# A change to a kernel

A Trainium2 kernel in Tile for eight cores. Each change is traced through the code before it is run; then its result is given, and at the end why.

## The inputs

From the reference program:

~~~python
D_MODEL = 1024
BATCH = 1
SEQ = 1024
DEPTH = 2
GRID_W = 64
CTX_LEN = 256
N_MIXERS = 4
EPS = 1e-6
ROPE_THETA = 10000.0
Q_BLOCK = 128
FNET_GROUPS = 8
FNET_GROUP_DIM = D_MODEL // FNET_GROUPS
DIFF_HEAD_DIM = 64
DIFF_HEADS = D_MODEL // (2 * DIFF_HEAD_DIM)
HGRN_EXPAND = 128
HGRN_HEADS = D_MODEL // HGRN_EXPAND
HGRN_HEAD_V = D_MODEL // HGRN_HEADS
HGRN_FORGET_DIM = HGRN_HEADS * HGRN_EXPAND
HGRN_CHUNK = 64
GQA_HEAD_DIM = 128
GQA_Q_HEADS = D_MODEL // GQA_HEAD_DIM
GQA_KV_HEADS = 2
GQA_GROUP = GQA_Q_HEADS // GQA_KV_HEADS
D_FF = -(-8 * D_MODEL // (3 * 256)) * 256
N_FNET_LAYERS = len(range(0, DEPTH, N_MIXERS))
N_DIFF_LAYERS = len(range(1, DEPTH, N_MIXERS))
N_HGRN_LAYERS = len(range(2, DEPTH, N_MIXERS))
N_GQA_LAYERS = len(range(3, DEPTH, N_MIXERS))
kernel_name = 'hybrid_interleaved_dit_trunk'
_drawn_inputs = setup_float32
def setup_float32(seed: int = 0) -> dict:
    key = jax.random.key(0)
    ks = iter(jax.random.split(key, 32))
    D = D_MODEL
    def nrm(shape, scale):
        return jax.random.normal(next(ks), shape, jnp.float32) * scale
    def gain(shape):
        return 1.0 + nrm(shape, 0.05)
    return {
        'x': nrm((BATCH, SEQ, D), 1.0),
        'c': nrm((BATCH, D), 1.0),
        'ctx': nrm((BATCH, CTX_LEN, D), 1.0),
        'c_ctx': nrm((D,), 1.0),
        'w_ada': nrm((DEPTH, D, 6 * D), 0.5 * D ** -0.5),
        'b_ada': nrm((DEPTH, 6 * D), 0.02),
        'norm_gain': gain((DEPTH, 2, D)),
        'ffn_w_in': nrm((DEPTH, D, 2 * D_FF), D ** -0.5),
        'ffn_w_out': nrm((DEPTH, D_FF, D), D_FF ** -0.5),
        'fnet_w_out': nrm((N_FNET_LAYERS, D, D), D ** -0.5),
        'fnet_b_out': nrm((N_FNET_LAYERS, D), 0.02),
        'diff_w_in': nrm((N_DIFF_LAYERS, D, 3 * D), D ** -0.5),
        'diff_q_gain': gain((N_DIFF_LAYERS, 2, DIFF_HEAD_DIM)),
        'diff_k_gain': gain((N_DIFF_LAYERS, 2, DIFF_HEAD_DIM)),
        'diff_lambda': nrm((N_DIFF_LAYERS, 4, DIFF_HEAD_DIM), 0.1),
        'diff_subln_gain': gain((N_DIFF_LAYERS, 2 * DIFF_HEAD_DIM)),
        'diff_w_out': nrm((N_DIFF_LAYERS, D, D), D ** -0.5),
        'hgrn_w_in': nrm((N_HGRN_LAYERS, D, 5 * D), D ** -0.5),
        'hgrn_lower_bound': nrm((2, DEPTH, HGRN_FORGET_DIM), 1.0),
        'hgrn_norm_gain': gain((N_HGRN_LAYERS, HGRN_HEAD_V)),
        'hgrn_w_out': nrm((N_HGRN_LAYERS, D, D), D ** -0.5),
        'gqa_w_in': nrm((N_GQA_LAYERS, D, (GQA_Q_HEADS + 2 * GQA_KV_HEADS) * GQA_HEAD_DIM), D ** -0.5),
        'gqa_q_gain': gain((N_GQA_LAYERS, GQA_HEAD_DIM)),
        'gqa_k_gain': gain((N_GQA_LAYERS, GQA_HEAD_DIM)),
        'gqa_w_out': nrm((N_GQA_LAYERS, D, D), D ** -0.5),
    }
def setup_float32(seed=0):
    import zlib
    import numpy as np
    out = dict(_drawn_inputs(seed))
    spreads = {}
    factors = {'fnet_b_out': 8.0,
     'diff_q_gain': 8.0,
     'diff_k_gain': 8.0,
     'diff_lambda': 4.231,
     'diff_subln_gain': 5.649}
    for name, (base, spread) in spreads.items():
        noise = np.random.default_rng([zlib.crc32(name.encode()), seed]).standard_normal(out[name].shape)
        drawn = base * np.exp(spread * noise) if base else spread * noise
        out[name] = __import__('jax').numpy.asarray(drawn.astype(out[name].dtype))
    for name, factor in factors.items():
        out[name] = (out[name] * factor).astype(out[name].dtype)
    return out
def setup_inputs():
    return {k: jnp.asarray(v).astype(jnp.bfloat16) for k, v in setup_float32(0).items()}
~~~

## The kernel

This version passes the check below.

~~~python
import math
from contextlib import ExitStack
import numpy as np
import concourse.bass as bass
from concourse import mybir
BF = mybir.dt.bfloat16
F16 = mybir.dt.float16
F32 = mybir.dt.float32
ACTF = mybir.ActivationFunctionType
ALU = mybir.AluOpType
AX = mybir.AxisListType
GROUPS = [list(range(8))]
WARM = (10, 8, 8, 6, 0)
D = 1024
FF = 2816
EPS = 1e-6
LAM_INIT = 0.8 - 0.6 * math.exp(-0.3)
CORES = ("core_a", "core_b", "hbm")
TD = mybir.DependencyInfo(mybir.DependencyClass.Sync, mybir.DependencyReason.DATA)
def input_shard_spec():
    return {}
def _dft_tables():
    n = np.arange(512)[:, None]
    r = np.arange(256)[None]
    ae = 2 * np.pi * ((n * 2 * r) % 1024) / 1024
    ao = 2 * np.pi * ((n * (2 * r + 1)) % 1024) / 1024
    ce, se, co, so = np.cos(ae), np.sin(ae), np.cos(ao), np.sin(ao)
    se[:, 0] = np.where(np.arange(512) % 2 == 0, 1.0, -1.0)
    t = np.concatenate([ce, se, co, so], 1).reshape(4, 128, 1024).transpose(1, 0, 2)
    return np.ascontiguousarray(t.reshape(128, -1)).astype(np.float16)
def _const16():
    c = np.arange(128)
    a = 2 * np.pi * ((c[:, None] * c[None]) % 128) / 128
    perm = np.zeros((128, 128))
    perm[c, (c // 64) * 64 + (c % 64 + 32) % 64] = 1.0
    blk = (c[:, None] // 64 == c[None] // 64).astype(float)
    sel = np.zeros((128, 256))
    sel[c, 96 + c // 4] = 1.0
    t = np.stack([np.cos(a), np.sin(a), -np.sin(a), np.eye(128), perm, blk, sel[:, :128], sel[:, 128:]], 1)
    return np.ascontiguousarray(t.reshape(128, -1)).astype(np.float16)
def _rope_tables():
    tok = np.arange(1024).reshape(8, 2, 64).transpose(1, 0, 2).reshape(-1)
    f = 10000.0 ** (-np.arange(16) / 16.0)
    ang = np.concatenate([(tok // 64)[:, None] * f, (tok % 64)[:, None] * f], 1)
    cos, sin = np.cos(ang), np.sin(ang)
    d = np.arange(128) % 64
    C = cos[:, d % 32].T
    S = sin[:, d % 32].T * np.where(d < 32, -1.0, 1.0)[:, None]
    return np.concatenate([C, S], 1).astype(np.float16)
def kernel(tc, ins, outs):
    nc = tc.nc
    pid = nc.partition_id()
    V, S, PE, GP = nc.vector, nc.scalar, nc.tensor, nc.gpsimd
    dft_d = nc.inline_tensor(_dft_tables(), name="dft_tab")
    c16_d = nc.inline_tensor(_const16(), name="c16_tab")
    rope_d = nc.inline_tensor(_rope_tables(), name="rope_tab")
    es = ExitStack()
    with es:
        es.enter_context(tc.manual_schedule())
        P = es.enter_context(tc.tile_pool(name="persist", bufs=1))
        ring = es.enter_context(tc.tile_pool(name="ring", bufs=8))
        oring = es.enter_context(tc.tile_pool(name="oring", bufs=11))
        big = []
        hold = [None]
        def wdma(out, in_, lag=3):
            d = nc.sync.dma_start(out=out, in_=in_)
            if len(big) >= lag:
                tc.add_manual_dep(d.ins, big[-lag].ins.name, TD, reason="queue depth")
            if hold[0] is not None:
                tc.add_manual_dep(d.ins, hold[0].ins.name, TD, reason="exchange first")
            big.append(d)
            return d
        def rtile(shape, dt=BF):
            return ring.tile(shape, dt, name="rw", tag="rw")
        def load_cols(src, c0, n, dyn=False, lag=3, mid=None):
            w = rtile([128, 8, n])
            s = src.rearrange("(k p) f -> p k f", p=128)
            for h in range(2):
                if h == 1 and mid is not None:
                    mid()
                wdma(w[:, 4 * h:4 * h + 4, :], s[:, 4 * h:4 * h + 4, bass.ds(c0, n) if dyn else slice(c0, c0 + n)], lag)
            return w
        def a2a(dst, src, pat):
            with tc.collective(replica_groups=GROUPS, shared_outs=[dst], sems=1) as cc:
                (recv,) = cc.sems
                inc = cc.remote_dma_broadcast_einops(dst, src, remote_sem=recv, rearrange=pat)
                cc.wait_inc(recv, inc, acquire=[dst])
        def ag(dst, src, pat="R p f -> S p R f"):
            with tc.collective(replica_groups=GROUPS, shared_outs=[dst], sems=1) as cc:
                (recv,) = cc.sems
                inc = cc.remote_dma_broadcast_einops(dst, src, remote_sem=recv, repeat=pat)
                cc.wait_inc(recv, inc, acquire=[dst])
        WK = es.enter_context(tc.tile_pool(name="work", bufs=1))
        XO = es.enter_context(ExitStack())
        xown = XO.enter_context(tc.tile_pool(name="xo", bufs=1)).tile([128, D], BF, name="xown")
        nc.sync.dma_start(out=xown[:], in_=ins["x"][0][bass.ds(pid * 128, 128), :])
        cstat = XO.enter_context(tc.tile_pool(name="xc", bufs=1)).tile([128, 256], BF, name="cstat")
        nc.sync.dma_start(out=cstat[:], in_=ins["ctx"][0][bass.ds(pid * 32, 32), :].rearrange("t (q c) -> (t q) c", q=4))
        rows = P.tile([71, 128], BF, name="rows")
        def row(r0, n, src):
            nc.sync.dma_start(out=rows[r0:r0 + n, :], in_=src)
        c16 = P.tile([128, 8, 128], F16, name="c16")
        Cc, Sc, nSc, ident, perm, blk = (c16[:, i, :] for i in range(6))
        eps = P.tile([128, 1], F32, name="eps")
        V.memset(eps[:], EPS)
        identb = P.tile([128, 128], BF, name="identb")
        onesb = P.tile([128, 128], BF, name="onesb")
        V.memset(onesb[:], 1.0)
        blkb = P.tile([128, 128], BF, name="blkb")
        ones = P.tile([128, 128], F16, name="ones")
        V.memset(ones[:], 1.0)
        dmy = P.tile([128, 1], F32, name="dmy")
        def preload(func):
            S.activation(dmy[:], eps[:], func)
        vecs = P.tile([128, 71], F32, name="vecs")
        mods = [P.tile([128, 48, 2], F32, name=f"mods{i}") for i in range(2)]
        xT = P.tile([128, 8, 160], F32, name="xT")
        cond = P.tile([128, 8, 2], F16, name="cond")
        HALF = ((0, 64), (64, 160))
        psF = es.enter_context(ExitStack())
        PSB = [psF.enter_context(tc.psum_pool(name="psF", bufs=1)), 5]
        def mm():
            return PSB[0].tile([128, 512], F32, name="mm", tag="mm" if len(PSB) == 2 else "st", bufs=PSB[1])
        def tpt(dt):
            return PSB[0].tile([128, 2048 // mybir.dt.size(dt)], dt, name="tp", tag="tp", bufs=2)
        def sst():
            return PSB[0].tile([128, 512], F32, name="ssp", tag="ssp", bufs=1)
        def ada(i, w, t0, n, r0):
            ps = mm()
            for t in range(n):
                for k in range(8):
                    PE.matmul(ps[:, 2 * t:2 * t + 2], w[:, k, t * 128:(t + 1) * 128], cond[:, k, :], start=k == 0, stop=k == 7)
            own = P.tile([128, n, 2], F32, name=f"modown{i}{t0}")
            V.tensor_tensor(own[:], ps[:, 0:2 * n].rearrange("p (t w) -> p t w", w=2),
                            vecs[:, r0:r0 + n].unsqueeze(2).broadcast_to([128, n, 2]), op=ALU.add)
            return mods[i][:, t0:t0 + 8 * n, :].rearrange("p (r t) w -> p r (t w)", r=8), own[:].rearrange("p t w -> p (t w)")
        def scale_of(i, j):
            a = P.tile([128, 8, 2], F32, name=f"a{i}{j}")
            sc = mods[i][:, (3 * j + 1) * 8:(3 * j + 2) * 8, :]
            g = vecs[:, 16 + (2 * i + j) * 8:24 + (2 * i + j) * 8].unsqueeze(2).broadcast_to([128, 8, 2])
            V.scalar_tensor_tensor(a[:], sc, 1.0, g, op0=ALU.add, op1=ALU.mult)
            return a
        def shift_of(i, j):
            return mods[i][:, 3 * j * 8:(3 * j + 1) * 8, :]
        def gate_of(i, j):
            return mods[i][:, (3 * j + 2) * 8:(3 * j + 3) * 8, :]
        def warm(n):
            if n:
                ps = mm()
                for _ in range(n):
                    PE.matmul(ps[:], ident, c16[:, 0:4, :].rearrange("p a b -> p (a b)"), start=True, stop=True)
        class Stat:
            def __init__(self, n):
                self.n, self.ps, self.pend = n, sst(), []
            def push(self, m, xap, nm=1):
                sq = WK.tile([128, 512], BF, name="sq", tag="sq", bufs=4)
                S.activation(sq[:, 0:nm * self.n].rearrange("p (m t) -> p m t", m=nm), xap, ACTF.Square)
                self.pend += [(m + i, sq[:, i * self.n:(i + 1) * self.n]) for i in range(nm)]
            def flush(self, keep=0):
                while len(self.pend) > keep:
                    m, sq = self.pend.pop(0)
                    PE.matmul(self.ps[:, 0:self.n], onesb[:], sq, start=m == 0, stop=m == 7)
            def rstd(self):
                self.flush()
                rs = WK.tile([128, 128], F32, name="nrs", tag="nrs", bufs=2)
                S.activation(rs[:, 0:self.n], self.ps[:, 0:self.n], ACTF.Abs_reciprocal_sqrt, bias=eps[:], scale=1.0 / D)
                return rs
        def premod(xsrc, n, a, g0=0, g1=8, eng=None, xa=None):
            if xa is None:
                xa = WK.tile([128, 8, 96], F32, name="xa", tag="xa", bufs=2)
            eng = eng or V
            eng.tensor_tensor(xa[:, g0:g1, 0:64], xsrc[:, g0:g1, 0:64], a[:, g0:g1, 0:1].broadcast_to([128, g1 - g0, 64]), op=ALU.mult)
            if n > 64:
                eng.tensor_tensor(xa[:, g0:g1, 64:n], xsrc[:, g0:g1, 64:n], a[:, g0:g1, 1:2].broadcast_to([128, g1 - g0, n - 64]), op=ALU.mult)
            return xa
        def modulate(dst, xa, rs, n, sh):
            for h in range(2):
                ms = slice(4 * h, 4 * h + 4)
                end = V.tensor_tensor((dst if sh is None else xa)[:, ms, 0:n], xa[:, ms, 0:n], rs[:, 0:n].unsqueeze(1).broadcast_to([128, 4, n]), op=ALU.mult)
                if sh is None:
                    continue
                V.tensor_tensor(dst[:, ms, 0:64], xa[:, ms, 0:64], sh[:, ms, 0:1].broadcast_to([128, 4, 64]), op=ALU.add)
                if n > 64:
                    V.tensor_tensor(dst[:, ms, 64:n], xa[:, ms, 64:n], sh[:, ms, 1:2].broadcast_to([128, 4, n - 64]), op=ALU.add)
            return end
        def residual(m, hf, ps, gate):
            x = xT[:, m, HALF[hf][0]:HALF[hf][1]]
            V.scalar_tensor_tensor(x[:, 0:64], ps[:, 0:64], gate[:, m, 0:1], x[:, 0:64], op0=ALU.mult, op1=ALU.add)
            if hf == 1:
                V.scalar_tensor_tensor(x[:, 64:96], ps[:, 64:96], gate[:, m, 1:2], x[:, 64:96], op0=ALU.mult, op1=ALU.add)
        hT = P.tile([128, 8, 160], F16, name="hT")
        with tc.tile_pool(name="fnet", bufs=1) as FP:
            xcol = FP.tile([128, 8, 128], BF, name="xcol")
            wdma(xcol[:], ins["x"][0].rearrange("(t p) c -> p t c", p=128)[:, :, bass.ds(pid * 128, 128)], 2)
            nc.sync.dma_start(out=c16[:].rearrange("p a b -> p (a b)"), in_=c16_d[:])
            tab = FP.tile([128, 4, 2, 512], F16, name="tab")
            for q in range(2):
                wdma(tab[:, 2 * q:2 * q + 2].rearrange("p a b c -> p (a b c)"), dft_d[:, q * 2048:(q + 1) * 2048], 2)
            row(0, 8, ins["c"].rearrange("a (k p) -> (a k) p", p=128))
            row(8, 8, ins["c_ctx"].rearrange("(k p) -> k p", p=128))
            row(68, 2, ins["b_ada"][0].rearrange("(t p) -> t p", p=128)[bass.ds(pid, 9), :][::8, :])
            row(70, 1, ins["norm_gain"][0, 0].rearrange("(t p) -> t p", p=128)[bass.ds(pid, 1), :])
            ctxc = FP.tile([128, 2, 128], BF, name="ctxc")
            nc.sync.dma_start(out=ctxc[:], in_=ins["ctx"][0].rearrange("(t p) c -> p t c", p=128)[:, :, bass.ds(pid * 128, 128)])
            wown = FP.tile([128, 8, 2, 128], BF, name="wown")
            wsrc = ins["w_ada"][0].rearrange("(k p) f -> p k f", p=128)
            for j in range(2):
                wdma(wown[:, :, j, :], wsrc[:, :, bass.ds(j * D + pid * 128, 128)])
            ctxown = FP.tile([32, D], BF, name="ctxown")
            rowsb = FP.tile([64, 128], BF, name="rowsb")
            brow = ins["b_ada"].rearrange("i (t p) -> i t p", p=128)
            def small():
                nc.sync.dma_start(out=ctxown[:], in_=ins["ctx"][0][bass.ds(pid * 32, 32), :])
                nc.sync.dma_start(out=rowsb[0:32, :], in_=ins["norm_gain"].rearrange("i j (k p) -> (i j k) p", p=128))
                nc.sync.dma_start(out=rowsb[32:40, :], in_=ins["fnet_b_out"].rearrange("a (k p) -> (a k) p", p=128))
                nc.sync.dma_start(out=rowsb[40:44, :], in_=brow[0][bass.ds(pid * 4 + 16, 4), :])
                nc.sync.dma_start(out=rowsb[44:46, :], in_=brow[1][bass.ds(pid * 2, 2), :])
                nc.sync.dma_start(out=rowsb[46:50, :], in_=brow[1][bass.ds(pid * 4 + 16, 4), :])
            wada0 = load_cols(ins["w_ada"][0], 2 * D + pid * 512, 512, True, mid=small)
            wf = [load_cols(ins["fnet_w_out"][0], 0, 512)]
            u = FP.tile([128, 2, 514], F16, name="u")
            v = FP.tile([128, 2, 514], F16, name="v")
            GP.memset(v[:], 0.0)
            junk = FP.tile([128, D], BF, name="junk")
            ssx = FP.tile([128, 2], F32, name="ssx")
            S.activation(junk[:], xown[:], ACTF.Square, accum_out=ssx[:, 0:1])
            S.activation(junk[:, 0:256], cstat[:], ACTF.Square, accum_out=ssx[:, 1:2])
            preload(ACTF.Abs_reciprocal_sqrt)
            ssall = FP.tile([128, 8, 2], F32, name="ssall")
            ag(ssall[:], ssx[:])
            V.tensor_copy(identb[:], ident)
            sel = FP.tile([128, 224], BF, name="sel")
            V.tensor_copy(sel[:], c16[:, 6:8, :].rearrange("p a b -> p (a b)")[:, 0:224])
            rst = FP.tile([128, 10], F32, name="rst")
            S.activation(rst[:, 0:8], ssall[:, :, 0], ACTF.Abs_reciprocal_sqrt, bias=eps[:], scale=1.0 / D)
            hl = FP.tile([128, 2, 8], BF, name="hl")
            V.tensor_copy(hl[:, 0, :], ssall[:, :, 1])
            V.tensor_tensor(hl[:, 1, :], ssall[:, :, 1], hl[:, 0, :], op=ALU.subtract)
            warm(4)
            cps = sst()
            for j in range(4):
                PE.matmul(cps[:, 0:4].rearrange("p (h t) -> p h t", h=2), sel[:, 96 - 32 * j:224 - 32 * j], hl[:, :, j::4], start=j == 0, stop=j == 3)
            warm(WARM[0] - 6)
            xp = tpt(BF)
            for m in range(8):
                PE.transpose(xp[:, m * 128:(m + 1) * 128], xown[:, m * 128:(m + 1) * 128], identb[:])
            xn = FP.tile([128, 10, 128], F16, name="xn")
            xs = FP.tile([128, 4, 128], F16, name="xs")
            xd = FP.tile([128, 4, 128], F16, name="xd")
            for t in range(4):
                S.activation(xn[:, 4 + t, :], xcol[:, 4 + t, :], ACTF.Copy, scale=rst[:, 4 + t:5 + t])
                V.tensor_scalar(xn[:, t, :], xcol[:, t, :], rst[:, t:t + 1], None, op0=ALU.mult)
            V.tensor_tensor(xs[:], xn[:, 0:4, :], xn[:, 4:8, :], op=ALU.add)
            V.tensor_tensor(xd[:], xn[:, 0:4, :], xn[:, 4:8, :], op=ALU.subtract)
            ch = FP.tile([128, 4], F32, name="ch")
            V.tensor_copy(ch[:], cps[:, 0:4])
            V.tensor_tensor(ch[:, 0:2], ch[:, 0:2], ch[:, 2:4], op=ALU.add)
            S.activation(rst[:, 8:10], ch[:, 0:2], ACTF.Abs_reciprocal_sqrt, bias=eps[:], scale=1.0 / D)
            vp = tpt(BF)
            PE.transpose(vp[:, 0:71], rows[:], identb[0:71, 0:71])
            V.tensor_copy(vecs[:, 0:16], vp[:, 0:16])
            V.tensor_copy(vecs[:, 68:71], vp[:, 68:71])
            preload(ACTF.Silu)
            S.activation(cond[:].rearrange("p k w -> p w k"), vecs[:, 0:16].rearrange("p (w k) -> p w k", w=2), ACTF.Silu)
            S.copy(xT[:, :, 0:128], xp[:].rearrange("p (m t) -> p m t", m=8))
            for t in range(2):
                V.tensor_scalar(xn[:, 8 + t, :], ctxc[:, t, :], rst[:, 8 + t:9 + t], None, op0=ALU.mult)
            pre = FP.tile([128, 3], F32, name="pre")
            V.tensor_scalar(pre[:, 0:1], vecs[:, 69:70], 1.0, None, op0=ALU.add)
            for w, n in ((0, 1024), (1, 256)):
                V.tensor_scalar(pre[:, 1 + w:2 + w], vecs[:, 70:71], 1.0 / math.sqrt(n * 128.0), None, op0=ALU.mult)
            pe_, po_, pc = mm(), mm(), mm()
            for t in range(4):
                PE.matmul(pe_[:], xs[:, t, :], tab[:, t, 0, :], start=t == 0, stop=t == 3)
            for t in range(4):
                PE.matmul(po_[:], xd[:, t, :], tab[:, t, 1, :], start=t == 0, stop=t == 3)
            pown = sst()
            for j in range(2):
                for k in range(8):
                    PE.matmul(pown[:, 2 * j:2 * j + 2], wown[:, k, j, :], cond[:, k, :], start=k == 0, stop=k == 7)
            osh = FP.tile([128, 2], F32, name="osh")
            osc = FP.tile([128, 2], F32, name="osc")
            for w, n in ((0, 1024), (1, 256)):
                V.tensor_scalar(osc[:, w:w + 1], pown[:, 2 + w:3 + w], pre[:, 0:1], pre[:, 1 + w:2 + w], op0=ALU.add, op1=ALU.mult)
                V.tensor_scalar(osh[:, w:w + 1], pown[:, w:w + 1], vecs[:, 68:69], n / math.sqrt(n * 128.0), op0=ALU.add, op1=ALU.mult)
            for t in range(2):
                PE.matmul(pc[:, 0:256], xn[:, 8 + t, :], tab[:, t, 0, ::2], start=t == 0, stop=t == 1)
            for w, n in ((0, 1024), (1, 256)):
                h = n // 2
                sc = osc[:, w:w + 1]
                if w == 0:
                    V.tensor_scalar(u[:, 0, 0:512:2], pe_[:, 0:256], sc, None, op0=ALU.mult)
                    V.tensor_scalar(u[:, 0, 1:512:2], po_[:, 0:256], sc, None, op0=ALU.mult)
                    S.activation(v[:, 0, 2:512:2], pe_[:, 257:512], ACTF.Copy, scale=sc)
                    S.activation(v[:, 0, 1:512:2], po_[:, 256:512], ACTF.Copy, scale=sc)
                    vz = pe_[:, 256:257]
                else:
                    V.tensor_scalar(u[:, 1, 0:h], pc[:, 0:h], sc, None, op0=ALU.mult)
                    S.activation(v[:, 1, 1:h], pc[:, h + 1:2 * h], ACTF.Copy, scale=sc)
                    vz = pc[:, h:h + 1]
                V.tensor_scalar(u[:, w, 0:1], u[:, w, 0:1], osh[:, w:w + 1], None, op0=ALU.add)
                V.tensor_scalar(u[:, w, h:h + 1], vz, sc, None, op0=ALU.mult)
            yA = FP.tile([128, 8, 160], F16, name="yA")
            for w, h in ((0, 512), (1, 128)):
                lo, hi = mm(), mm()
                PE.matmul(lo[:, 0:h], Cc, u[:, w, 0:h], start=True, stop=False)
                PE.matmul(lo[:, 0:h], nSc, v[:, w, 0:h], start=False, stop=True)
                PE.matmul(hi[:, 0:h], Cc, u[:, w, 1:h + 1], start=True, stop=False)
                PE.matmul(hi[:, 0:h], Sc, v[:, w, 1:h + 1], start=False, stop=True)
                a, b = (0, 128) if w == 0 else (128, 160)
                V.tensor_copy(yA[:, 0:4, a:b], lo[:, 0:h].rearrange("p (s t) -> p s t", s=4))
                yw = S.copy(yA[:, 4:8, a:b], hi[:, 0:h][:, ::-1].rearrange("p (s t) -> p s t", s=4))
            vpb = tpt(BF)
            PE.transpose(vpb[:, 0:50], rowsb[0:50, :], identb[0:50, 0:50])
            V.tensor_copy(vecs[:, 16:66], vpb[:, 0:50])
            md, mo = ada(0, wada0, 16, 4, 56)
            warm(WARM[1])
            preload(ACTF.Abs_reciprocal_sqrt)
            V.tensor_copy(blkb[:], blk)
            xp2 = tpt(BF)
            for m in range(8):
                PE.transpose(xp2[:, m * 32:(m + 1) * 32], ctxown[:, m * 128:(m + 1) * 128], identb[0:32, 0:32])
            S.copy(xT[:, :, 128:160], xp2[:, 0:256].rearrange("p (m t) -> p m t", m=8))
            yT = FP.tile([128, 8, 160], F16, name="yT")
            hold[0] = yw
            wf.append(load_cols(ins["fnet_w_out"][0], 512, 512))
            with tc.collective(replica_groups=GROUPS, shared_outs=[md, yT[:]], sems=2) as cc:
                i1 = cc.remote_dma_broadcast_einops(yT[:], yA[:], remote_sem=cc.sems[1], rearrange="R p S f -> S p R f")
                i0 = cc.remote_dma_broadcast_einops(md, mo, remote_sem=cc.sems[0], repeat="R p f -> S p R f")
                cc.wait_inc(cc.sems[0], i0, acquire=[md])
                cc.wait_inc(cc.sems[1], i1, acquire=[yT[:]])
            gb = FP.tile([128, 8, 2], F32, name="gb")
            g01 = gate_of(0, 0)
            V.tensor_tensor(gb[:], g01, vecs[:, 48:56].unsqueeze(2).broadcast_to([128, 8, 2]), op=ALU.mult)
            def add_bias(a, b, w):
                V.tensor_tensor(xT[:, :, a:b], xT[:, :, a:b], gb[:, :, w:w + 1].broadcast_to([128, 8, b - a]), op=ALU.add)
            add_bias(0, 64, 0)
            a02, sh02 = scale_of(0, 1), shift_of(0, 1)
            def wf_half(hf, ms, st):
                a, b = HALF[hf]
                for m in ms:
                    ps = mm()
                    for k in range(8):
                        PE.matmul(ps[:, 0:b - a], wf[m // 4][:, k, (m % 4) * 128:(m % 4 + 1) * 128], yT[:, k, a:b], start=k == 0, stop=k == 7)
                    residual(m, hf, ps, g01)
                    st.push(m, xT[:, m:m + 1, a:b])
                    st.flush(3)
            st = None
            for hf, (a, b) in enumerate(HALF):
                st = Stat(b - a)
                wf_half(hf, range(8), st)
                if hf == 0:
                    add_bias(64, 128, 0)
                    add_bias(128, 160, 1)
                xa = premod(xT[:, :, a:b], b - a, a02)
                rs = st.rstd()
                modulate(hT[:, :, a:b], xa, rs, b - a, sh02)
            preload(ACTF.Silu)
        XO.close()
        psF.close()
        actT = P.tile([128, 22, 160], BF, name="actT")
        def load_in(i, c):
            w = rtile([128, 8, 2, 256])
            wi = ins["ffn_w_in"][i].rearrange("(k p) f -> p k f", p=128)
            for a in range(2):
                wdma(w[:, :, a, :], wi[:, :, a * FF + c * 256:a * FF + (c + 1) * 256])
            return w
        def load_out(i, c):
            w = oring.tile([128, 2, 1024], BF, name="ow", tag="ow")
            wdma(w[:], ins["ffn_w_out"][i].rearrange("(j p) d -> p j d", p=128)[:, 2 * c:2 * c + 2, :])
            return w
        def up_mm(w, h, a, b):
            n = b - a
            pg, pu_ = mm(), mm()
            for ps, g in ((pg, 0), (pu_, 1)):
                for j in range(2):
                    for k in range(8):
                        PE.matmul(ps[:, j * n:(j + 1) * n], w[:, k, g, j * 128:(j + 1) * 128], h[:, k, a:b], start=k == 0, stop=k == 7)
            return pg, pu_
        def up_act(c, pgu, a, b):
            n = b - a
            sl = WK.tile([128, 320], F32, name="sl", tag="sl", bufs=2)
            S.activation(sl[:, 0:2 * n], pgu[0][:, 0:2 * n], ACTF.Silu)
            V.tensor_tensor(actT[:, 2 * c:2 * c + 2, a:b], sl[:, 0:2 * n].rearrange("p (j t) -> p j t", j=2),
                            pgu[1][:, 0:2 * n].rearrange("p (j t) -> p j t", j=2), op=ALU.mult)
        def up(c, w, h, a, b):
            up_act(c, up_mm(w, h, a, b), a, b)
        QP = es.enter_context(ExitStack())
        Q = QP.enter_context(tc.tile_pool(name="qkv", bufs=1, reuse_waits="tile"))
        rope = Q.tile([128, 2, 1024], F16, name="rope")
        rows2 = Q.tile([3, 128], BF, name="rows2")
        lamb = Q.tile([128, 4, 64], BF, name="lamb")
        vec2 = P.tile([128, 3], F32, name="vec2")
        nlam = P.tile([128, 1], F32, name="nlam")
        kz = [P.tile([128, 1280], F16, name=f"kz{c}") for c in range(2)]
        qz = [P.tile([128, 1024], F16, name=f"qz{c}") for c in range(2)]
        va = P.tile([128, 10, 130], BF, name="va")
        for c in range(2):
            oth = slice(64 - 64 * c, 128 - 64 * c)
            GP.memset(kz[c][oth], 1.0)
        GP.memset(va[:, :, 128:129], 1.0)
        mz = [P.tile([128, 128], F16, name=f"mz{i}") for i in range(3)]
        for m_ in mz:
            GP.memset(m_[:], 0.0)
        psG = es.enter_context(ExitStack())
        PSB[1] = 4
        PSB[0] = psG.enter_context(tc.psum_pool(name="psG", bufs=1, reuse_waits="tile"))
        accA = PSB[0].tile([128, 8, 64], F32, name="accA", tag="accA")
        accB = [PSB[0].tile([128, n, 96], F32, name=f"accB{n}", tag=f"accB{n}") for n in (5, 3)]
        def acc(m, hf):
            if hf == 0:
                return accA[:, m, :]
            return accB[0][:, m, :] if m < 5 else accB[1][:, m - 5, :]
        def out_mm(ow, j, m, hf):
            a, b = HALF[hf]
            PE.matmul(acc(m, hf), ow[j // 2][:, j % 2, m * 128:(m + 1) * 128], actT[:, j, a:b], start=False, stop=j == 21 and (m == 7 or (m == 4 and hf == 1)))
        zw = P.tile([128, 128], BF, name="zw")
        GP.memset(zw[:], 0.0)
        zx = P.tile([128, 512], BF, name="zx")
        GP.memset(zx[:], 0.0)
        for a_, n in ((accB[0], 480), (accB[1], 288), (accA, 512)):
            PE.matmul(a_[:].rearrange("p a t -> p (a t)"), zw[:], zx[:, 0:n], start=True, stop=False)
        def out_all(j, hfs=(0, 1)):
            for m in range(8):
                for hf in hfs:
                    out_mm(ow, j, m, hf)
        SPLIT = 9
        win0, ow = [], []
        for c in range(11):
            win0.append(load_in(0, c))
            ow.append(load_out(0, c))
            if c == 7:
                wada1 = load_cols(ins["w_ada"][1], pid * 256, 256, True)
        for i, nm in enumerate(("diff_q_gain", "diff_k_gain")):
            nc.sync.dma_start(out=rows2[i:i + 1, :], in_=ins[nm].rearrange("a c d -> a (c d)"))
        nc.sync.dma_start(out=rows2[2:3, :], in_=ins["diff_subln_gain"][:, :])
        nc.sync.dma_start(out=lamb[:], in_=ins["diff_lambda"].rearrange("a j d -> a (j d)").broadcast_to([128, 256]).rearrange("p (j d) -> p j d", j=4))
        wqkv = rtile([128, 8, 3, 128])
        wsrc = ins["diff_w_in"][0].rearrange("(k p) (s f) -> p k s f", p=128, s=3)
        for i in (1, 0, 2):
            wdma(wqkv[:, :, i, :], wsrc[:, :, i, bass.ds(pid * 128, 128)])
        nc.sync.dma_start(out=rope[:].rearrange("p a b -> p (a b)"), in_=rope_d[:])
        for hf in range(2):
            for c in range(2):
                up(c, win0[c], hT, *HALF[hf])
        for c in range(2, SPLIT):
            up(c, win0[c], hT, 0, 160)
            for j in (2 * c - 4, 2 * c - 3):
                out_all(j)
        g02 = gate_of(0, 1)
        HP = es.enter_context(ExitStack())
        H = HP.enter_context(tc.tile_pool(name="hall", bufs=1, reuse_waits="tile"))
        hh = [H.tile([128, 8, 64], F16, name="hA"), H.tile([128, 8, 96], F16, name="hB")]
        hall = [H.tile([128, 8, 8, 64], F16, name="hallA"), H.tile([128, 8, 8, 96], F16, name="hallB")]
        def out_pe(hf):
            for g0, g1 in (((0, 5), (5, 8)) if hf == 1 else ((0, 8),)):
                for m in range(g0, g1):
                    for j in range(20, 22):
                        out_mm(ow, j, m, hf)
        def out_gate(hf, g0, g1):
            n = g1 - g0
            src = accA[:] if hf == 0 else accB[0 if g0 == 0 else 1][:]
            which = "B" if n == 5 else "A"
            w = HALF[hf][1] - HALF[hf][0]
            tmp = WK.tile([128, 480 if n == 5 else 512], F32, name="rtmp" + which, tag="rtmp" + which, bufs=1)[:, 0:n * w].rearrange("p (m t) -> p m t", m=n)
            V.tensor_tensor(tmp[:, 0:n, 0:64], src[:, :, 0:64], g02[:, g0:g1, 0:1].broadcast_to([128, n, 64]), op=ALU.mult)
            if hf == 1:
                V.tensor_tensor(tmp[:, 0:n, 64:96], src[:, :, 64:96], g02[:, g0:g1, 1:2].broadcast_to([128, n, 32]), op=ALU.mult)
            return tmp
        def out_add(hf, st, g0, g1, tmp):
            a, b = HALF[hf]
            for e0, e1 in (((0, 4), (4, 8)) if hf == 0 else ((g0, g1),)):
                V.tensor_tensor(xT[:, e0:e1, a:b], xT[:, e0:e1, a:b], tmp[:, e0 - g0:e1 - g0, 0:b - a], op=ALU.add)
                st.push(e0, xT[:, e0:e1, a:b], e1 - e0)
                xas[hf] = premod(xT[:, :, a:b], b - a, a11, e0, e1, GP if e0 == 0 else V, xas[hf])
        xas = [None, None]
        ag(*ada(1, wada1, 0, 2, 60))
        a11, sh11 = scale_of(1, 0), shift_of(1, 0)
        up(9, win0[9], hT, *HALF[0])
        for j in (14, 15):
            out_all(j)
        up(9, win0[9], hT, *HALF[1])
        for j in (16, 17):
            out_all(j)
        for hf in range(2):
            up(10, win0[10], hT, *HALF[hf])
        preload(ACTF.Abs_reciprocal_sqrt)
        for j in (18, 19):
            out_all(j, (0,))
        out_pe(0)
        for j in (18, 19):
            out_all(j, (1,))
        out_pe(1)
        sh16 = Q.tile([128, 8, 2], F16, name="sh16")
        V.tensor_copy(sh16[:], sh11)
        sts = [Stat(64), Stat.__new__(Stat)]
        sts[1].n, sts[1].pend = 96, []
        out_add(0, sts[0], 0, 8, out_gate(0, 0, 8))
        rs = sts[0].rstd()
        tmp = out_gate(1, 0, 5)
        modulate(hh[0], xas[0], rs, 64, None)
        bps = mm()
        def bias_mm(i):
            for k in range(8):
                PE.matmul(bps[:, 2 * i:2 * i + 2], wqkv[:, k, i, :], sh16[:, k, :], start=k == 0, stop=k == 7)
        bias_mm(1)
        bias_mm(0)
        warm(WARM[2])
        CC = es.enter_context(ExitStack())
        cc = CC.enter_context(tc.collective(replica_groups=GROUPS, shared_outs=[hall[0][:], hall[1][:]], sems=2))
        hpat = [(hall[hf][:].rearrange("p r k t -> p r (k t)"), hh[hf][:].rearrange("p k t -> p (k t)")) for hf in range(2)]
        inca = cc.remote_dma_broadcast_einops(*hpat[0], remote_sem=cc.sems[0], repeat="R p f -> S p R f")
        out_add(1, sts[1], 0, 5, tmp)
        tmp = out_gate(1, 5, 8)
        out_add(1, sts[1], 5, 8, tmp)
        sts[1].ps = sst()
        rs = sts[1].rstd()
        hold[0] = modulate(hh[1], xas[1], rs, 96, None)
        wada2 = load_cols(ins["w_ada"][1], 2 * D + pid * 512, 512, True)
        bias_mm(2)
        lt = Q.tile([128, 2, 64], F32, name="lt")
        ls = Q.tile([128, 4], F32, name="ls")
        rp2 = mm()
        PE.matmul(rp2[:, 0:3], rows2[:], identb[0:3, 0:3], start=True, stop=True)
        V.tensor_copy(vec2[:], rp2[:, 0:3])
        V.tensor_scalar(vec2[:, 0:1], vec2[:, 0:1], 0.125, None, op0=ALU.mult)
        V.tensor_scalar(vec2[:, 2:3], vec2[:, 2:3], 1.0 - LAM_INIT, None, op0=ALU.mult)
        gq, gk, gsub = (vec2[:, i:i + 1] for i in range(3))
        warm(WARM[3])
        incb = cc.remote_dma_broadcast_einops(*hpat[1], remote_sem=cc.sems[1], repeat="R p f -> S p R f")
        cc.wait_inc(cc.sems[0], inca, acquire=[hall[0][:]])
        cc.wait_inc(cc.sems[1], incb, acquire=[hall[1][:]])
        CC.close()
        V.tensor_tensor(lt[:], lamb[:, 0:4:2, :], lamb[:, 1:4:2, :], op=ALU.mult)
        V.tensor_reduce(ls[:, 0:2], lt[:], axis=AX.X, op=ALU.add)
        bvec = Q.tile([128, 3, 2], F32, name="bvec")
        bg = Q.tile([128, 2, 2], F32, name="bg")
        V.tensor_copy(bvec[:].rearrange("p a b -> p (a b)"), bps[:, 0:6])
        V.tensor_tensor(bg[:], bvec[:, 0:2, :], vec2[:, 0:2].unsqueeze(2).broadcast_to([128, 2, 2]), op=ALU.mult)
        psG.close()
        AT = es.enter_context(ExitStack())
        PB = AT.enter_context(tc.psum_pool(name="psB", bufs=1, reuse_waits="tile"))
        def mmq():
            return PB.tile([128, 512], F32, name="mmq", tag="st", bufs=2)
        KC = ((0, 512), (768, 1280), (512, 768))
        mxs = {}
        def p1(qt, ch):
            k0, k1 = KC[ch]
            if qt not in mxs:
                mxs[qt] = P.tile([128, 2, 3], F32, name="mx", tag="mx", bufs=4)
            sp = PB.tile([128, 2, 512], F32, name="sp", tag="sp", bufs=2)
            for c in range(2):
                r = slice(64 * c, 64 * c + 64)
                PE.matmul(sp[:, c, 0:k1 - k0], qz[c][r, qt * 128:(qt + 1) * 128], kz[c][r, k0:k1], start=True, stop=True)
            V.tensor_reduce(mxs[qt][:, :, ch], sp[:, :, 0:k1 - k0], axis=AX.X, op=ALU.max)
            if ch == 2:
                mr = P.tile([128, 2], F32, name="mr", tag="mr", bufs=2)
                V.tensor_reduce(mr[:], mxs[qt][:], axis=AX.X, op=ALU.max)
                V.tensor_scalar(mz[qt % 3][:, 64::-64], mr[:], -1.0, None, op0=ALU.mult)
        def proj(i, mov, n):
            ps = mmq()
            out = ps[:, 0:n].rearrange("p (r t) -> p r t", r=8)
            for k in range(8):
                ins_ = PE.matmul(out, wqkv[:, k, i, :], mov(k), start=k == 0, stop=k == 7)
            return ps, ins_
        def ep1(ps, g, n):
            t16 = Q.tile([128, 512], F16, name="t16", tag="t16", bufs=3)
            sq = Q.tile([128, 512], BF, name="sqq", tag="sqq", bufs=3)
            i, w = (0 if g is gq else 1), (0 if n == 512 else 1)
            S.activation(t16[:, 0:n], ps[:, 0:n], ACTF.Identity, scale=g, bias=bg[:, i, w:w + 1])
            S.activation(sq[:, 0:n], ps[:, 0:n], ACTF.Square, bias=bvec[:, i, w:w + 1])
            return t16, sq, n
        def ep2(t, dst, d0, r0):
            t16, sq, n = t
            pss = PB.tile([128, 512], F32, name="pss", tag="o", bufs=2)
            PE.matmul(pss[:, 0:n], blkb[:], sq[:, 0:n], start=True, stop=True)
            rr = Q.tile([128, 512], F16, name="rr", tag="rr", bufs=2)
            S.activation(rr[:, 0:n], pss[:, 0:n], ACTF.Abs_reciprocal_sqrt, bias=eps[:], scale=1.0 / 64)
            if r0 is None:
                return t16, rr, None, dst, d0, r0, n
            prt = PB.tile([128, 512], F32, name="prt", tag="o", bufs=2)
            PE.matmul(prt[:, 0:n], perm, t16[:, 0:n], start=True, stop=True)
            r1 = Q.tile([128, 512], F16, name="r1", tag="r1", bufs=2)
            GP.tensor_tensor(r1[:], t16[:], rope[:, 0, r0:r0 + 512], op=ALU.mult)
            return r1, rr, prt, dst, d0, r0, n
        def ep3(t):
            rot, rr, prt, dst, d0, r0, n = t
            if prt is not None:
                r2 = Q.tile([128, 512], F16, name="r2", tag="r2", bufs=2)
                sm = Q.tile([128, 512], F16, name="rot", tag="rot", bufs=2)
                V.tensor_tensor(r2[:], prt[:], rope[:, 1, r0:r0 + 512], op=ALU.mult)
                V.tensor_tensor(sm[:], rot[:], r2[:], op=ALU.add)
                rot = sm
            for c in range(2):
                own = slice(64 * c, 64 * c + 64)
                V.tensor_tensor(dst[c][own, d0:d0 + n], rot[own, 0:n], rr[own, 0:n], op=ALU.mult)
        def v1(ps, n):
            vt = Q.tile([128, 512], BF, name="vt", tag="vt", bufs=2)
            w = 0 if n == 512 else 1
            S.activation(vt[:, 0:n], ps[:, 0:n], ACTF.Identity, bias=bvec[:, 2, w:w + 1])
            return vt
        def v2(vt, n, t0):
            tp = PB.tile([128, 512], BF, name="vtp", tag="o", bufs=2)
            for i in range(n // 128):
                PE.transpose(tp[:, i * 128:(i + 1) * 128], vt[:, i * 128:(i + 1) * 128], identb[:])
            S.copy(va[:, t0:t0 + n // 128, 0:128], tp[:, 0:n].rearrange("p (a b) -> p a b", b=128))
        def lat(hf):
            return lambda k: hall[hf][:, :, k, 0:64]
        ka, _ = proj(1, lat(0), 512)
        e_ka = ep1(ka, gk, 512)
        qa, _ = proj(0, lat(0), 512)
        e_qa = ep1(qa, gq, 512)
        ep3(ep2(e_ka, kz, 0, 0))
        pva, _ = proj(2, lat(0), 512)
        ep3(ep2(e_qa, qz, 0, 0))
        vta = v1(pva, 512)
        kb, hold[0] = proj(1, lat(1), 512)
        e_kb = ep1(kb, gk, 512)
        p1(0, 0)
        p1(1, 0)
        v2(vta, 512, 0)
        kc_, _ = proj(1, lambda k: hall[1][:, :, k, 64:96], 256)
        x_kb = ep2(e_kb, kz, 768, 512)
        e_kc = ep1(kc_, gk, 256)
        ep3(x_kb)
        qb, _ = proj(0, lat(1), 512)
        x_kc = ep2(e_kc, kz, 512, None)
        e_qb = ep1(qb, gq, 512)
        ep3(x_kc)
        p1(0, 1)
        p1(0, 2)
        pvb, _ = proj(2, lat(1), 512)
        x_qb = ep2(e_qb, qz, 512, 512)
        vtb = v1(pvb, 512)
        p1(1, 1)
        p1(1, 2)
        pvc, _ = proj(2, lambda k: hall[1][:, :, k, 64:96], 256)
        preload(ACTF.Exp)
        S.activation(ls[:, 2:4], ls[:, 0:2], ACTF.Exp)
        PSB[:] = [PB, 2, 0]
        ag(*ada(1, wada2, 16, 4, 62))
        PSB.pop()
        wo = [load_cols(ins["diff_w_out"][0], h * 512, 512) for h in range(2)]
        win1 = [load_in(1, c) for c in range(6)]
        wout1 = [load_out(1, c) for c in range(11)]
        oA = [P.tile([128, 8, 64], F16, name=f"oA{i}") for i in range(2)]
        oT = [P.tile([128, 8, 64], F16, name=f"oT{i}") for i in range(2)]
        mhalf = P.tile([128, 1], F32, name="mhalf")
        V.memset(mhalf[:], -0.5)
        HP.close()
        A_ = AT.enter_context(tc.tile_pool(name="att", bufs=1, reuse_waits="tile"))
        pTs, pos, ods, o16s = {}, {}, {}, {}
        def mrow(qt):
            mp = PB.tile([128, 128], F32, name="mp", tag="st", bufs=2)
            PE.matmul(mp[:], mz[qt % 3][:], ident, start=True, stop=True)
            copy = V.tensor_copy if qt == 7 else S.copy
            copy(qz[0][64:128, qt * 128:(qt + 1) * 128], mp[64:128, :])
            copy(qz[1][0:64, qt * 128:(qt + 1) * 128], mp[0:64, :])
        def p2(qt, u):
            if u == 0:
                pTs[qt] = A_.tile([128, 20, 128], BF, name="pT", tag="pT", bufs=3)
            st = PB.tile([128, 4, 128], F32, name="st", tag="st", bufs=2)
            for i in range(4):
                c, kt = divmod(4 * u + i, 10)
                PE.matmul(st[:, i, :], kz[c][:, kt * 128:(kt + 1) * 128], qz[c][:, qt * 128:(qt + 1) * 128], start=True, stop=True)
            S.activation(pTs[qt][:, 4 * u:4 * u + 4, :], st[:], ACTF.Exp)
        def av(qt, c):
            if c == 0:
                pos[qt] = PB.tile([128, 2, 130], F32, name="po", tag="o", bufs=2)
            for kt in range(10):
                PE.matmul(pos[qt][:, c, 0:129], pTs[qt][:, 10 * c + kt, :], va[:, kt, 0:129], start=kt == 0, stop=kt == 9)
        def diff(qt):
            po = pos[qt]
            rz = A_.tile([128, 2], F32, name="rz", tag="rz", bufs=2)
            V.reciprocal(rz[:], po[:, :, 128])
            V.tensor_tensor(rz[:, 1:2], rz[:, 1:2], nlam[:], op=ALU.mult)
            t1 = A_.tile([128, 128], F32, name="t1", tag="t1", bufs=2)
            V.tensor_scalar(t1[:], po[:, 1, 0:128], rz[:, 1:2], None, op0=ALU.mult)
            od = A_.tile([128, 128], F32, name="od", tag="od", bufs=2)
            V.scalar_tensor_tensor(od[:], po[:, 0, 0:128], rz[:, 0:1], t1[:], op0=ALU.mult, op1=ALU.add)
            ods[qt] = od
        def sub_sq(qt):
            t2 = A_.tile([128, 128], F32, name="t2", tag="t2", bufs=2)
            ss = A_.tile([128, 1], F32, name="oss", tag="oss", bufs=2)
            S.activation(t2[:], ods[qt][:], ACTF.Square, accum_out=ss[:])
            return ss
        def sub_rs(ss):
            rs = A_.tile([128, 1], F32, name="ors", tag="ors", bufs=2)
            S.activation(rs[:], ss[:], ACTF.Abs_reciprocal_sqrt, bias=eps[:], scale=1.0 / 128)
            return rs
        def sub_o(eng, qt, rs):
            o16s[qt] = A_.tile([128, 128], F16, name="o16", tag="o16", bufs=2)
            eng.tensor_scalar(o16s[qt][:], ods[qt][:], rs[:, 0:1], None, op0=ALU.mult)
        def subln(qt):
            ss = sub_sq(qt)
            GP.tensor_scalar(ss[:], ss[:], 1.0 / 128, EPS, op0=ALU.mult, op1=ALU.add)
            rs = A_.tile([128, 1], F32, name="ors", tag="ors", bufs=2)
            GP.tensor_tensor(rs[:], ss[:], mhalf[:], op=ALU.pow)
            sub_o(GP, qt, rs)
        def put(qt):
            tp = PB.tile([128, 128], F16, name="otp", tag="st", bufs=2)
            PE.transpose(tp[:], o16s[qt][:], ident)
            r = (qt % 4) * 2
            dst = oA[qt // 4][:, r:r + 2, :].rearrange("p a t -> p (a t)")
            if qt in (4, 5):
                V.tensor_scalar(dst, tp[:], gsub, None, op0=ALU.mult)
            else:
                S.activation(dst, tp[:], ACTF.Copy, scale=gsub)
        g11 = gate_of(1, 0)
        a12, sh12 = scale_of(1, 1), shift_of(1, 1)
        h1 = hT[:, :, 0:128]
        def wo_half(hf, ms, tile_):
            a, b = 64 * hf, 64 * hf + 64
            for m in ms:
                ps = tile_()
                for k in range(8):
                    g = PE.matmul(ps[:, 0:64], wo[m // 4][:, k, (m % 4) * 128:(m % 4 + 1) * 128], oT[hf][:, k, :], start=k == 0, stop=k == 7)
                V.scalar_tensor_tensor(xT[:, m, a:b], ps[:, 0:64], g11[:, m, 0:1], xT[:, m, a:b], op0=ALU.mult, op1=ALU.add)
                if hf == 1 and m % 4 == 3:
                    stl[hf].push(m - 3, xT[:, m - 3:m + 1, a:b], 4)
            return g
        class Half(Stat):
            def __init__(self):
                self.n, self.ps, self.pend = 64, None, []
        stl = [Half(), Half()]
        spp = []
        def mmp():
            if not spp:
                t = PB.tile([128, 2, 512], F32, name="sp", tag="sp", bufs=2)
                spp.extend((t[:, 1], t[:, 0]))
            return spp.pop()
        XC = es.enter_context(ExitStack())
        mrow(0)
        ep3(x_qb)
        for i in range(8):
            n1 = i + 2
            if i == 7:
                cc.wait_inc(cc.sems[0], inc0, acquire=[oT[0][:]])
            p2(i, 0)
            if i == 0:
                p1(2, 0)
            p2(i, 1)
            if i == 0:
                p1(2, 1)
                v2(vtb, 512, 6)
                v2(v1(pvc, 256), 256, 4)
                V.tensor_tensor(nlam[:], ls[:, 3:4], ls[:, 2:3], op=ALU.subtract)
                V.tensor_scalar(nlam[:], nlam[:], -LAM_INIT, None, op0=ALU.add)
            if i > 0:
                av(i - 1, 0)
            if i + 1 < 8:
                mrow(i + 1)
            if i > 1:
                subln(i - 2)
            p2(i, 2)
            if n1 < 8:
                p1(n1, 2)
            if i > 0:
                av(i - 1, 1)
            p2(i, 3)
            if i > 0:
                diff(i - 1)
            if n1 + 1 < 8:
                p1(n1 + 1, 0)
            p2(i, 4)
            if n1 + 1 < 8:
                p1(n1 + 1, 1)
            if i == 7:
                av(7, 0)
            if i > 1:
                put(i - 2)
            if i == 5:
                cc = XC.enter_context(tc.collective(replica_groups=GROUPS, shared_outs=[oT[0][:], oT[1][:]], sems=2))
                inc0 = cc.remote_dma_broadcast_einops(oT[0][:], oA[0][:], remote_sem=cc.sems[0], rearrange="R p S f -> S p R f")
        ss6 = sub_sq(6)
        preload(ACTF.Abs_reciprocal_sqrt)
        wo_half(0, (0,), mmp)
        av(7, 1)
        rs6 = sub_rs(ss6)
        diff(7)
        wo_half(0, (1,), mmp)
        sub_o(V, 6, rs6)
        ss7 = sub_sq(7)
        rs7 = sub_rs(ss7)
        wo_half(0, (2,), mmp)
        put(6)
        sub_o(V, 7, rs7)
        put(7)
        wo_half(0, (3,), mmp)
        xa = premod(xT[:, :, 0:64], 64, a12, 0, 4, eng=GP)
        inc1 = cc.remote_dma_broadcast_einops(oT[1][:], oA[1][:], remote_sem=cc.sems[1], rearrange="R p S f -> S p R f")
        cc.wait_inc(cc.sems[1], inc1, acquire=[oT[1][:]])
        XC.close()
        wo_half(0, range(4, 8), mmp)
        stl[0].push(0, xT[:, 0:4, 0:64], 4)
        stl[0].push(4, xT[:, 4:8, 0:64], 4)
        premod(xT[:, :, 0:64], 64, a12, 4, 8, xa=xa)
        stl[0].ps = mmp()
        rs = stl[0].rstd()
        modulate(h1[:, :, 0:64], xa, rs, 64, sh12)
        AT.close()
        QP.close()
        PSB[1] = 6
        PSB[0] = es.enter_context(tc.psum_pool(name="psC", bufs=1, reuse_waits="tile"))
        FN = es.enter_context(tc.tile_pool(name="fin", bufs=1, reuse_waits="tile"))
        id32 = P.tile([128, 128], F32, name="id32")
        x2n = FN.tile([128, D], F32, name="x2n")
        G2 = FN.tile([128, D], F32, name="G2")
        g12 = gate_of(1, 1)
        V.tensor_copy(id32[:], ident)
        warm(WARM[4])
        stl[1].ps = PSB[0].tile([128, 512], F32, name="ssp", tag="ssp", bufs=1)
        hold[0] = wo_half(1, range(8), mm)
        xa = premod(xT[:, :, 64:128], 64, a12)
        pg = [up_mm(win1[0], h1, 0, 64)]
        rs = stl[1].rstd()
        preload(ACTF.Silu)
        modulate(h1[:, :, 64:128], xa, rs, 64, sh12)
        up_act(0, pg[0], 0, 64)
        for c in range(1, 4):
            up(c, win1[c], h1, 0, 64)
        for c in range(6, 11):
            win1.append(load_in(1, c))
        dgs = []
        for m in range(8):
            dgs.append(FN.tile([128, 128], F16, name=f"dg{m}"))
            GP.tensor_scalar(dgs[m][:], ident, g12[:, m, 0:1], None, op0=ALU.mult)
        def natural(h):
            tp = mm()
            gp = mm()
            for q in range(4):
                m = h * 4 + q
                PE.transpose(tp[:, q * 128:(q + 1) * 128], xT[:, m, 0:128], id32[:])
                PE.matmul(gp[:, q * 128:(q + 1) * 128], ones, dgs[m][:], start=True, stop=True)
            S.copy(x2n[:, h * 512:(h + 1) * 512], tp[:])
            S.copy(G2[:, h * 512:(h + 1) * 512], gp[:])
        for c in range(4):
            up(c, win1[c], h1, 64, 128)
        for c in range(4, 11):
            up(c, win1[c], h1, 0, 128)
            if c in (6, 8):
                natural((c - 6) // 2)
        fin = FN.tile([128, D], BF, name="fin")
        fall = [FN.tile([128, 8, w], BF, name=f"fall{i}") for i, w in enumerate((256, 256, 256, 256))]
        TT = es.enter_context(ExitStack())
        PIECES = (256, 256, 256, 256)
        NP = len(PIECES)
        cut = [sum(PIECES[:i]) for i in range(NP + 1)]
        cc = TT.enter_context(tc.collective(replica_groups=GROUPS, shared_outs=[f[:] for f in fall], sems=NP))
        incs, stores = [], []
        def arrive(c):
            cc.wait_inc(cc.sems[c], incs[c], acquire=[fall[c][:]])
        for c in range(NP):
            cs, n = slice(cut[c], cut[c + 1]), PIECES[c]
            ps = mm()
            for j in range(22):
                PE.matmul(ps[:, 0:n], actT[:, j, 0:128], wout1[j // 2][:, j % 2, cs], start=j == 0, stop=j == 21)
            ft = FN.tile([128, 512], F32, name="ft", tag="ft", bufs=2)
            V.tensor_tensor(ft[:, 0:n], ps[:, 0:n], G2[:, cs], op=ALU.mult)
            last = V.tensor_tensor(fin[:, cs], ft[:, 0:n], x2n[:, cs], op=ALU.add)
            incs.append(cc.remote_dma_broadcast_einops(fall[c][:], fin[:, cs], remote_sem=cc.sems[c], repeat="R p f -> S p R f"))
            if c > 0:
                arrive(c - 1)
        arrive(NP - 1)
        TT.close()
        for c in range(NP):
            cs = slice(cut[c], cut[c + 1])
            d = nc.sync.dma_start(out=outs[0][0].rearrange("(r p) d -> p r d", p=128)[:, :, cs], in_=fall[c][:])
            if c == NP - 2:
                tc.add_manual_dep(d.ins, last.ins.name, TD, reason="the last exchange goes first")
~~~

## The check

Each version is built for the chip and then run in the instruction-level simulator with its race detector on. The run must end, and the outputs must be finite and agree with the reference within bounds. A version can fail by a data race, a semaphore race, a deadlock, NaN or inf, wrong values, a read of memory that it has not written, or a refusal by the build. The simulator fills memory that was never written with NaN and refuses most reads of bytes that still belong to an earlier tile. Tile gives a tile its slot at its first write; tiles of one tag take their slots in the order in which the code first writes them, while other ready work may be reordered; a deadlock over slots is found when the kernel is built.

## Change 1, to the kernel above

~~~diff
--- before.py
+++ after.py
@@ -629,17 +629,14 @@
         ep3(x_kc)
         p1(0, 1)
         p1(0, 2)
+        x_qb = ep2(e_qb, qz, 512, 512)
+        preload(ACTF.Exp)
         pvb, _ = proj(2, lat(1), 512)
-        x_qb = ep2(e_qb, qz, 512, 512)
+        ep3(x_qb)
+        p1(1, 1)
         vtb = v1(pvb, 512)
-        p1(1, 1)
-        p1(1, 2)
         pvc, _ = proj(2, lambda k: hall[1][:, :, k, 64:96], 256)
-        preload(ACTF.Exp)
         S.activation(ls[:, 2:4], ls[:, 0:2], ACTF.Exp)
-        PSB[:] = [PB, 2, 0]
-        ag(*ada(1, wada2, 16, 4, 62))
-        PSB.pop()
         wo = [load_cols(ins["diff_w_out"][0], h * 512, 512) for h in range(2)]
         win1 = [load_in(1, c) for c in range(6)]
         wout1 = [load_out(1, c) for c in range(11)]
@@ -731,18 +728,18 @@
             return spp.pop()
         XC = es.enter_context(ExitStack())
         mrow(0)
-        ep3(x_qb)
         for i in range(8):
             n1 = i + 2
             if i == 7:
                 cc.wait_inc(cc.sems[0], inc0, acquire=[oT[0][:]])
             p2(i, 0)
             if i == 0:
+                p1(1, 2)
                 p1(2, 0)
             p2(i, 1)
             if i == 0:
+                v2(vtb, 512, 6)
                 p1(2, 1)
-                v2(vtb, 512, 6)
                 v2(v1(pvc, 256), 256, 4)
                 V.tensor_tensor(nlam[:], ls[:, 3:4], ls[:, 2:3], op=ALU.subtract)
                 V.tensor_scalar(nlam[:], nlam[:], -LAM_INIT, None, op0=ALU.add)
@@ -757,6 +754,10 @@
                 p1(n1, 2)
             if i > 0:
                 av(i - 1, 1)
+            if i == 1:
+                PSB[:] = [PB, 2, 0]
+                ag(*ada(1, wada2, 16, 4, 62))
+                PSB.pop()
             p2(i, 3)
             if i > 0:
                 diff(i - 1)
~~~

### Trace

1. Diff, in order.
 - Hunk 1a: `ep2(e_qb, qz, 512, 512)` goes ahead of `proj(2, lat(1), 512)`; tags "o", "st", "rr", "r1".
 - Hunk 1b: `preload(ACTF.Exp)` moves up; it writes `dmy`.
 - Hunk 1c: `ep3(x_qb)` moves ahead of `p1(1, 1)`; it writes `qz[c][own, 512:1024]`.
 - Hunk 1d: `p1(1, 2)` leaves, and the gather of `ada(1, wada2, 16, 4, 62)` leaves; the latter fills `mods[1][:, 16:48, :]`.
 - Hunk 2: `p1(1, 2)` enters trip 0 after `p2(0, 0)`; `v2(vtb, 512, 6)` precedes `p1(2, 1)`.
 - Hunk 3: the `ada` gather enters trip 1 after `av(0, 1)`, with the `PSB` swap around it.

2. Hunks 1a and 1c: does "o" (two slots) run out? `ep2` takes `pss` and `prt`; `rr` consumes `pss`, and `ep3` consumes `prt` before the next "o" tile, the `vtp` in `v2(vtb, 512, 6)`. The columns written, 512:1024, belong to queries 4 to 7. `p1(1, 1)` and `p2(0, u)` read columns 0:256, and `p1(4, 0)` comes only in trip 1. Closed by those ranges.

3. Hunk 1b: does the earlier table load spoil later functions? After it come `v1` with Identity and the Exp on `ls`. The Trainium skill, on ScalarE activation LUTs, says the compiler back end puts a load before each activation that needs one. `dmy` is read by nothing. This costs time at most.

4. Hunk 2: is `mz[1]` ready for `mrow(1)`? `p1(1, 0)` and `p1(1, 1)` fill `mxs[1][:, :, 0:2]`; `p1(1, 2)` now fills column 2 after `p2(0, 0)` and writes `mz[1][:, 64::-64]`. `mrow(1)` follows `p2(0, 1)`. For query 2, `p1(2, 0)`, `p1(2, 1)` and `p1(2, 2)` all land in trip 0, and `mrow(2)` is in trip 1. `mx` has four slots, with at most two queries live at once. At the last trip `n1 = 9` skips all scoring. Complete.

5. `pvc` holds one "st" slot until `v1(pvc, 256)` in trip 0. Can `mp` and two `st` tiles pass through the other? `pvb` has been read by `vtb = v1(pvb, 512)`, so its slot is free; `mp` is copied out, then each `st` is read by Exp before the next. Yes. `v2(vtb, ...)` fills `va` tiles 6 to 9 and the next `v2` fills 4 and 5, both before `av(0, 0)` in trip 1.

6. Does the late release of `wada2` lock the ring of 8? Live in "rw": `wqkv`, `wada2`, `wo` ×2, `win1` ×6, ten in all. `wqkv` ends at `pvc`. The last `win1` load then waits for the `ada` matmuls of trip 1, traced later. The queue may stall, but those matmuls need only `wada2`, `cond` and an "st" tile, none from the stalled loads. The passing code likewise traces `win0` loads 9 to 11 before any `up`, so a slot may wait on later-traced work. No cycle appears.

7. Hunk 3, the swap: `mm()` sees `len(PSB) == 3`, hence tag "st", bufs 2; `pop()` restores length 2, and nothing between calls `mm()`. Closed.

8. Hunk 3, the gathered bytes: who reads `mods[1][:, 16:48, :]` first? `gate_of` and `shift_of` only return access patterns. `scale_of`, however, emits `V.scalar_tensor_tensor(a[:], sc, 1.0, g, ...)`. The line `a12, sh12 = scale_of(1, 1), shift_of(1, 1)` stands before `XC`, outside every hunk, so before the loop. There `sc = mods[i][:, (3 * j + 1) * 8:(3 * j + 2) * 8, :]` with i = 1, j = 1 is columns 32:40.

9. Are columns 32:40 filled by anything earlier? The first gather, `ada(1, wada1, 0, 2, 60)`, gives `t0:t0 + 8 * n` = 0:16. The second gives 16:48 and is now traced in trip 1. No memset touches `mods`. The tile was first written at columns 0:16, so it has its slot, but 32:40 holds never-written bytes.

10. Could dependency tracking put the gather first? The read precedes the write in the code, so the order recorded is write after read: the collective must follow the read. `a12` is computed once and feeds `premod(xT[:, :, 0:64], 64, a12, ...)` and the final FFN.

11. Forecast: the slot and table questions close. The certain fault, on every schedule, is the VectorE read of `mods[1][:, 32:40, :]` before any write.

Verdict before the run: it reads memory that it has not written, or goes out of bounds (chance of passing: 3 in 100).

### Result

The version read memory that it had not written, or went out of bounds.

~~~text
concourse.bass_interp.WorkerFailure: Worker process crashed during simulation: 1 (exit code 1), 2 (exit code 1), 3 (exit code 1), 4 (exit code 1), 5 (exit code 1), 6 (exit code 1), 7 (exit code 1), 8 (exit code 1)
Worker 1 raised RuntimeError: Attempt to read data for sbuf tensor mods1_138 (id: 18) accessed memory that's uninitialized
(The other workers' errors are in this exception's `raised`, and on stderr.)
~~~

## Trying a fix

Steps 8 to 10 already found the fault. The tensor named in the message, `mods1_138`, is `mods[1]`, whose columns 32:40 `scale_of(1, 1)` reads before the loop, while the gather of 16:48 now follows in trip 1. The computation of `a12` has to follow that gather.

~~~diff
--- before.py
+++ after.py
@@ -705,5 +705,4 @@
                 S.activation(dst, tp[:], ACTF.Copy, scale=gsub)
         g11 = gate_of(1, 0)
-        a12, sh12 = scale_of(1, 1), shift_of(1, 1)
         h1 = hT[:, :, 0:128]
         def wo_half(hf, ms, tile_):
@@ -771,4 +770,6 @@
             if i > 1:
                 put(i - 2)
+            if i == 4:
+                a12, sh12 = scale_of(1, 1), shift_of(1, 1)
             if i == 5:
                 cc = XC.enter_context(tc.collective(replica_groups=GROUPS, shared_outs=[oT[0][:], oT[1][:]], sems=2))
~~~

The read of columns 32:40 now follows the acquiring gather, so it waits for the count, and the first `premod` with `a12` comes after the loop. `g11` and `sh12` are only access patterns, used after the loop. VectorE may wait in trip 4, but the gather needs nothing from that trip on any core. The remaining risk is a fault the crash hid, and not one over slots, which the build would have found: `win1[5]` waits for `wada2` to be released in trip 1, and the "st" slots carry one more tile there. Neither closes a cycle. Chance of passing: 88 in 100.

The patched version passed the check.

The run confirms that building `a12` in trip 4 removes the uninitialized read and that nothing else fails in the simulator; the patched version was not run on a chip. The patch cures the fault and keeps every move of change 1. It gives up only the early place of `a12`: the build is the last work traced in trip 4, so VectorE work from trip 5 on now stands behind the gather's count. `a12` could be built at any point traced between the gather in trip 1 and the first `premod` that takes it.

## Why change 1 failed

The rule that decides is settled for `cc.wait_inc`: by default it executes nothing, and this core's later reads and writes of the buffers in `acquire=` wait for the count, while those traced earlier do not. A read traced ahead of the gather therefore does not wait for that gather's count. Before the change the gather was traced ahead of `scale_of(1, 1)`, which protected that read. By the code a chip would be harmed too: `a12` would be built from whatever SBUF held.

The trace in hindsight. Steps 8 and 9 decided it: `scale_of` emits an instruction at the call, and only the moved gather covers the columns it reads. Step 10's order, read first and collective after, agrees with the message.

Step 6 is false in "Live in "rw": `wqkv`, `wada2`, `wo` ×2, `win1` ×6, ten in all": eight slots hold at most eight tiles; ten is the number claiming them. Its "The last `win1` load then waits" holds: with `wqkv` freed, nine claims remain for eight slots, and the slot freed by `wada2` is the one the ninth needs.

Step 7 is false as written in "nothing between calls `mm()`": `ada` itself calls it once between the swap and `pop()`, which is what the swap is for. No other call stands there, so its conclusion holds.

The patched version keeps the gather in trip 1, so its pass settles the ring doubt of step 6, and the slot and `mz` doubts of steps 2, 4 and 5, for the simulator.

To carry over. When a gather is moved later, list every helper that touches its destination and separate those that return a slice from those that emit an instruction at the call. Every instruction meant to read the gathered bytes must be traced after the gather: for the second kind that is the call itself, for the first kind it is each later line that uses the slice.
